# A change to a kernel

A Trainium2 kernel in Tile for eight cores. Each change is traced through the code before it is run; then its result is given, and at the end why.

## The inputs

From the reference program:

~~~python
D_MODEL = 1024
BATCH = 1
SEQ = 512
DEPTH = 1
HEAD_DIM = 64
N_HEADS = D_MODEL // HEAD_DIM
SWA_Q_HEADS = 3 * N_HEADS // 8
NSA_Q_HEADS = SWA_Q_HEADS
FOX_HEADS = N_HEADS - SWA_Q_HEADS - NSA_Q_HEADS
KV_HEADS = 2
GQA_GROUP = SWA_Q_HEADS // KV_HEADS
Q_BLOCK = 128
SWA_WINDOW = 128
CMP_BLOCK = 32
CMP_STRIDE = 16
SEL_BLOCK = 64
SEL_TOP_N = 8
NSA_WINDOW = 512
SEL_Q_CHUNK = 32
SEL_FORCE = 1.0e4
FORGET_BIAS_INIT = 3.0
N_EXPERTS = 32
TOP_K = 4
D_EXPERT = D_MODEL
SWIGLU_LIMIT = 7.0
SWIGLU_ALPHA = 1.702
MOE_BLOCK = 128
LN_EPS = 1e-5
FOX_W = FOX_HEADS * HEAD_DIM
SWA_QW = SWA_Q_HEADS * HEAD_DIM
NSA_QW = NSA_Q_HEADS * HEAD_DIM
KV_W = KV_HEADS * HEAD_DIM
COL_SIZES = (FOX_W, FOX_W, FOX_W, FOX_HEADS,
             SWA_QW, KV_W, KV_W,
             NSA_QW, KV_W, KV_W, KV_W, KV_W, KV_W, KV_W, 3 * NSA_Q_HEADS)
N_IN_COLS = sum(COL_SIZES)
FOX_F_OFFSET = 3 * FOX_W
kernel_name = "hybrid_fox_swa_nsa_moe_deepnorm"
_drawn_inputs = setup_float32
def setup_float32(seed: int = 0) -> dict:
    key = jax.random.key(0)
    ks = jax.random.split(key, 18)
    beta = (8.0 * DEPTH) ** -0.25
    L, D = DEPTH, D_MODEL
    def nrm(k, shape, scale):
        return scale * jax.random.normal(k, shape, jnp.float32)
    x = nrm(ks[0], (BATCH, SEQ, D), 1.0)
    w_in = nrm(ks[1], (L, D, N_IN_COLS), D ** -0.5)
    b_in = nrm(ks[2], (L, N_IN_COLS), 0.01).at[:, FOX_F_OFFSET:FOX_F_OFFSET + FOX_HEADS].add(FORGET_BIAS_INIT)
    sinks = nrm(ks[3], (L, SWA_Q_HEADS), 0.5)
    cmp_pe = nrm(ks[4], (L, 2, CMP_BLOCK, HEAD_DIM), 0.02)
    cmp_w1 = nrm(ks[5], (L, 2, CMP_BLOCK * HEAD_DIM, HEAD_DIM), (CMP_BLOCK * HEAD_DIM) ** -0.5)
    cmp_w2 = nrm(ks[6], (L, 2, HEAD_DIM, HEAD_DIM), HEAD_DIM ** -0.5)
    w_out = nrm(ks[7], (L, D, D), beta * D ** -0.5)
    ln1_g = 1.0 + nrm(ks[8], (L, D), 0.02)
    ln1_b = nrm(ks[9], (L, D), 0.02)
    router_w = nrm(ks[10], (L, D, N_EXPERTS), D ** -0.5)
    router_b = nrm(ks[11], (L, N_EXPERTS), 0.01)
    w_gate_up = nrm(ks[12], (L, N_EXPERTS, D, 2 * D_EXPERT), D ** -0.5)
    b_gate_up = nrm(ks[13], (L, N_EXPERTS, 2 * D_EXPERT), 0.01)
    w_down = nrm(ks[14], (L, N_EXPERTS, D_EXPERT, D), beta * D_EXPERT ** -0.5)
    b_down = nrm(ks[15], (L, N_EXPERTS, D), 0.01)
    ln2_g = 1.0 + nrm(ks[16], (L, D), 0.02)
    ln2_b = nrm(ks[17], (L, D), 0.02)
    return {"x": x, "w_in": w_in, "b_in": b_in, "sinks": sinks,
            "cmp_pe": cmp_pe, "cmp_w1": cmp_w1, "cmp_w2": cmp_w2, "w_out": w_out,
            "ln1_g": ln1_g, "ln1_b": ln1_b, "router_w": router_w, "router_b": router_b,
            "w_gate_up": w_gate_up, "b_gate_up": b_gate_up, "w_down": w_down,
            "b_down": b_down, "ln2_g": ln2_g, "ln2_b": ln2_b}
def setup_float32(seed=0):
    import zlib
    import numpy as np
    out = dict(_drawn_inputs(seed))
    spreads = {}
    factors = {'sinks': 4.712,
     'cmp_pe': 8.0,
     'router_b': 3.604,
     'b_gate_up': 8.0,
     'b_down': 8.0,
     'ln2_g': 2.858,
     'ln2_b': 2.874}
    for name, (base, spread) in spreads.items():
        noise = np.random.default_rng([zlib.crc32(name.encode()), seed]).standard_normal(out[name].shape)
        drawn = base * np.exp(spread * noise) if base else spread * noise
        out[name] = jnp.asarray(drawn.astype(out[name].dtype))
    for name, factor in factors.items():
        out[name] = (out[name] * factor).astype(out[name].dtype)
    return out
def setup_inputs():
    return {k: jnp.asarray(v).astype(jnp.bfloat16) for k, v in setup_float32(0).items()}
~~~

## The kernel

This version passes the check below. Parts that the changes do not touch are left out, as marked.

~~~python
import numpy as np
import ml_dtypes
from contextlib import ExitStack
import concourse.bass as bass
from concourse import mybir
from concourse.replica_groups import PhysicalAddress, get_dma_mask_from_physical, logical_to_physical_core_id
BF = mybir.dt.bfloat16
F32 = mybir.dt.float32
ALU = mybir.AluOpType
ACTF = mybir.ActivationFunctionType
AX = mybir.AxisListType
C = 96
ALPHA = 2.0 ** 0.25
NEG = -1.0e30
GROUPS = [list(range(8))]
DBG = False
NF = 11 + 128
NJ = 3
def input_shard_spec():
    ax = ("core_a", "core_b", "hbm")
    return {
        "w_gate_up": (None, ax, None, None),
        "w_down": (None, ax, None, None),
        "b_gate_up": (None, ax, None),
        "b_down": (None, ax, None),
    }
def _tables():
# ... lines 28 to 39 left out
    for r in range(8):
        b, g = r // 2, r % 2
        fox = r < 2
        h = r - 2
        lo = 1.0 if h % 2 == 0 else 0.0
        pf[r, :, 0] = 1.0 if fox else lo
        pf[r, :, 1] = 0.0 if fox else 1.0 - lo
        pf[r, :, 2] = 0.0 if fox else lo
        pf[r, :, 3] = 1.0 if fox else 1.0 - lo
        pf[r, :, 4] = 1.0 if fox else 0.0
        pf[r, :, 5] = 0.0 if fox else 1.0
        sl = 0.0 if fox else ns[h]
        pf[r, :, 6] = sl
        pf[r, :, 7] = (p >= 31)
# ... lines 54 to 68 left out
def kernel(tc, ins, outs):
# ... lines 70 to 75 left out
    V, A, G_, T, SP = nc.vector, nc.scalar, nc.gpsimd, nc.tensor, nc.sync
# ... lines 77 to 79 left out
    pers = st.enter_context(tc.tile_pool(name="pers", bufs=1))
    cb = pers.tile([128, 5 * 128 + C], BF, name="cb")
    ident, cmask, avgb, triubd, iota1 = (cb[:, 0:128], cb[:, 128:256], cb[:, 384:512], cb[:, 512:640], cb[:, 640:640 + C])
    xg = pers.tile([128, 8, 512], BF, name="xg")
    xgg = pers.tile([128, 8, 32], BF, name="xgg")
    gbT = pers.tile([128, 16], F32, name="gbT")
    bguf = pers.tile([128, 2, 32], F32, name="bguf")
    g1b = pers.tile([128, 2, 512], BF, name="g1b")
    rwg = pers.tile([128, 8, 32], F32, name="rwg")
    cbb = pers.tile([128, 32], F32, name="cbb")
    rz = pers.tile([128, 512], F32, name="rz")
    ones1 = pers.tile([1, 128], BF, name="ones1")
    onesbd = pers.tile([128, 128], BF, name="onesbd")
    idf = pers.tile([128, 128], F32, name="idf")
    avgf = pers.tile([128, 128], F32, name="avgf")
    sgnf = pers.tile([128, 128], F32, name="sgnf")
    epsr = pers.tile([1, 5], F32, name="epsr")
    onef = pers.tile([128, 128], F32, name="onef")
    xgm = pers.tile([128, 8, 32], BF, name="xgm")
    w01 = st.enter_context(tc.tile_pool(name="w01", bufs=1))
    gw, dw = {}, {}
    chunks = []
    def after(i, j):
        tc.add_manual_dep(i.ins, j.ins.name, mybir.DependencyInfo(mybir.DependencyClass.Sync, mybir.DependencyReason.DATA), reason="gate")
    gate_on = []
    def stream(dst, src):
        i = SP.dma_start(out=dst, in_=src)
        if gate_on:
            after(i, gate_on.pop())
        chunks.append(i)
        if len(chunks) > 4:
            tc.add_manual_dep(i.ins, chunks[-5].ins.name,
                              mybir.DependencyInfo(mybir.DependencyClass.Sync, mybir.DependencyReason.DATA), reason="throttle")
    def load_gu(pool, e, name, js=range(8)):
        if e not in gw:
            gw[e] = pool.tile([128, 8, 2048], BF, name=name)
        gt = gw[e]
        src = ins["w_gate_up"][0, e].rearrange("(k p) f -> p k f", p=128)
        for j in js:
            for h in range(2):
                stream(gt[:, j, 1024 * h:1024 * h + 1024].rearrange("p (k f) -> p k f", k=4), src[:, 4 * h:4 * h + 4, 256 * j:256 * j + 256])
    def load_dn(pool, e, name):
        if e not in dw:
            dw[e] = pool.tile([128, 8, 1024], BF, name=name)
        dt_ = dwv(e)
        src = ins["w_down"][0, e].rearrange("(k p) f -> p k f", p=128)
        for c in range(2):
            for n in range(2):
                for h in range(2):
                    f = 512 * n + 256 * c
                    stream(dt_[:, c, 4 * h:4 * h + 4, n, :], src[:, 4 * h:4 * h + 4, f:f + 256])
    def dwv(e):
        return dw[e][:].rearrange("p a b -> p (a b)").rearrange("p (c j n q) -> p c j n q", c=2, j=8, n=2)
    ps = st.enter_context(tc.tile_pool(name="ps", bufs=1, space=bass.MemoryType.PSUM))
    at = ExitStack()
    ap = at.enter_context(tc.tile_pool(name="attn", bufs=1))
    wk = at.enter_context(tc.tile_pool(name="work", bufs=2))
    sm = at.enter_context(tc.tile_pool(name="small", bufs=8))
    def pmm():
        return ps.tile([128, 512], F32, name="mm", bufs=4)
    def ptt(dt_=F32, n=512):
        return ps.tile([128, n], dt_, name="tt", bufs=2)
    def pac():
        return ps.tile([128, 512], F32, name="ac", bufs=2)
    A.preload_act_table_set("natural_log_exp_and_others")
    x_sb = ap.tile([128, 4, 1024], BF, name="x_sb")
    xv = ins["x"][0].rearrange("(i p) d -> p i d", p=128)
    A.dma_start(out=cb[:, 0:128], in_=cb_d[:, 0:128])
# ... lines 148 to 156 left out
    def bnd(v, lo, hi):
        return v.with_bounds(min_val=lo, max_val=hi, guaranteed_mod_val=0, out_of_modulus=1)
# ... lines 159 to 171 left out
    wu = ap.tile([128, 8, 387], BF, name="wu")
    bu = ap.tile([1, 387], BF, name="bu")
    brow = ap.tile([1, b_in.shape[1]], BF, name="wo")
    A.dma_start(out=brow[:], in_=b_in[0:1, :])
    A.dma_start(out=cb[:, 128:], in_=cb_d[:, 128:])
    pf = ap.tile([128, NF], F32, name="pf")
    A.dma_start(out=pf[:], in_=pf_d[bass.ds(pid, 1), :, :].rearrange("a p c -> (a p) c"))
    wc = ap.tile([128, 8, 128], BF, name="wc")
    bc = ap.tile([1, 128], BF, name="bc")
    for i in range(2):
        SP.dma_start(out=wc[:, :, 64 * i:64 * i + 64], in_=wv[:, :, bass.ds(coff[i], 64)])
        G_.tensor_copy(out=bc[:, 64 * i:64 * i + 64], in_=brow[:, bass.ds(coff[i], 64)])
    SP.dma_start(out=wu[:, :, 384:387], in_=wv[:, :, bass.ds(fgoff, 3)])
    G_.tensor_copy(out=bu[:, 384:387], in_=brow[:, bass.ds(fgoff, 3)])
    w1 = ap.tile([128, 32, 64], BF, name="w1")
# ... lines 187 to 191 left out
        G_.tensor_copy(out=bu[:, 64 * u:64 * u + 64], in_=brow[:, bass.ds(uoff[u], 64)])
    wj = ap.tile([128, 8, 320], BF, name="wj")
    bj = ap.tile([1, 320], BF, name="bj")
# ... lines 195 to 197 left out
        G_.tensor_copy(out=bj[:, o_:o_ + n], in_=brow[:, bass.ds(jo, n)])
        o_ += n
    JSK, JSV = 192, 256
    pbt = ap.tile([128, 257], BF, name="pbt")
    G_.dma_start(out=pbt[:], in_=pb_d[bass.ds(pid, 1), :, :].rearrange("a p c -> (a p) c"))
    pe_sb = ap.tile([32, 2, 64], BF, name="pe_sb")
    G_.dma_start(out=pe_sb[:], in_=ins["cmp_pe"][0].rearrange("i p d -> p i d"))
    w2 = ap.tile([128, 64], BF, name="w2")
    G_.dma_start(out=w2[:], in_=ins["cmp_w2"][0].rearrange("i a b -> (i a) b"))
    snk = ap.tile([128, 3], BF, name="snk")
    G_.dma_start(out=snk[:], in_=ins["sinks"][0:1, bass.ds(bnd(grp * 3, 0, 3), 3)].to_broadcast([128, 3]))
    xo = ap.tile([128, 512], BF, name="xo")
    for n in range(2):
        SP.dma_start(out=xo[64 * n:64 * n + 64, :], in_=ins["x"][0, bass.ds(bnd(pid * 64, 0, 448), 64), 512 * n:512 * n + 512])
    bgr = ap.tile([32, 256], BF, name="bgr")
    G_.dma_start(out=bgr[:], in_=ins["b_gate_up"][0].rearrange("e (j c) -> (e j) c", c=256))
    gbr = ap.tile([16, 128], BF, name="gbr")
    G_.dma_start(out=gbr[0:8, :], in_=ins["ln1_g"][0].rearrange("(k p) -> k p", p=128))
    G_.dma_start(out=gbr[8:16, :], in_=ins["ln1_b"][0].rearrange("(k p) -> k p", p=128))
    rb = ap.tile([1, 32], BF, name="rb")
    G_.dma_start(out=rb[:], in_=ins["router_b"][0:1, :])
    rw = ap.tile([128, 8, 32], BF, name="rw")
    SP.dma_start(out=rw[:], in_=ins["router_w"][0].rearrange("(k p) e -> p k e", p=128))
    wo = ap.tile([128, 8, 1024], BF, name="wo")
# ... lines 222 to 232 left out
    wz = pers.tile([128, 512], BF, name="wz")
    V.memset(wz[:], 0.0)
    def warm(n):
        w_ = pmm()
        for _ in range(n):
            T.matmul(w_[:], lhsT=wz[:, 0:128], rhs=wz[:], start=True, stop=True)
    V.memset(ones1[:], 1.0)
    tu = ap.tile([128, 512], BF, name="tu")
# ... lines 241 to 244 left out
    V.tensor_copy(out=tu[:, 0:128], in_=cb[:, 256:384])
    a2j = ap.tile([128, 8, 2, 64], BF, name="a2j")
    G_.memset(a2j[:], 0.0)
    G_.tensor_copy(out=idf[:], in_=ident)
    G_.tensor_copy(out=avgf[:], in_=avgb)
    G_.memset(sgnf[0:64, :], 1.0)
    G_.memset(sgnf[64:128, :], -1.0)
    G_.tensor_tensor(out=sgnf[:], in0=sgnf[:], in1=avgf[:], op=ALU.mult)
# ... lines 253 to 255 left out
    idah = ap.tile([128, 2, 128], BF, name="idah")
    idaf = ap.tile([128, 128], F32, name="idaf")
    G_.tensor_scalar(out=idaf[:], in0=idf[:], scalar1=ALPHA, scalar2=None, op0=ALU.mult)
    G_.tensor_copy(out=idah[:, 0, :], in_=idaf[:])
    G_.tensor_tensor(out=idah[:, 1, :], in0=idaf[:], in1=idah[:, 0, :], op=ALU.subtract)
    man = at.enter_context(tc.manual_schedule(engines={mybir.EngineType.PE}))
    warm(5)
    xT = ap.tile([128, 8, 512], BF, name="xT")
# ... lines 264 to 268 left out
        V.tensor_copy(out=xT[:, 0:4, i * 128:i * 128 + 128], in_=tpv[:, 0:4, :])
        A.copy(xT[:, 4:8, i * 128:i * 128 + 128], tpv[:, 4:8, :])
        warm(1)
    kk = [ap.tile([128, 16, 32], BF, name=f"kk{h}") for h in range(2)]
# ... lines 273 to 275 left out
        V.tensor_copy(out=kk[h][:, :, 31:32], in_=tpp[:, 16 * h:16 * h + 16].unsqueeze(2))
    xw = ap.tile([128, 8, 256], BF, name="xw")
    V.tensor_copy(out=xw[:, :, 128:256], in_=xT[:, :, bass.ds(bnd(blk * 128, 0, 384), 128)])
    V.tensor_copy(out=xw[:, :, 0:128], in_=xT[:, :, bass.ds(bnd(pblk * 128, 0, 256), 128)])
    a2u = ap.tile([128, 8, 64], BF, name="a2u")
    a2ud = ap.tile([128, 8, 64], BF, name="a2ud")
    P = {}
    def unit_a(i):
# ... lines 284 to 292 left out
        for u in range(2):
            s_ = ss[u]
            sb = wk.tile([128, 512], F32, name="sb")
            mx = sm.tile([128, 1], F32, name="mx")
            V.tensor_tensor_reduce(out=sb[:, 0:nk], in0=s_[:, 0:nk], in1=bias[u][:, 0:nk], scale=-1.0,
                                   scalar=3.0e38, op0=ALU.add, op1=ALU.min, accum_out=mx[:])
            p_ = wk.tile([128, nk], BF, name=f"p_{i}", bufs=2)
            su = sm.tile([128, 1], F32, name="su")
            A.activation(p_[:], sb[:, 0:nk], ACTF.Exp, bias=mx[:], scale=-1.0, accum_out=su[:])
            P[i, u] = [p_, su]
    def unit_b(i):
        nk = 128 * (i + 1)
        for u in range(2):
            p_, su = P[i, u]
            dg = wk.tile([128, 128], BF, name="dg", bufs=4)
# ... lines 308 to 313 left out
            pb = wk.tile([128, 512], BF, name="pb", bufs=4)
# ... lines 315 to 319 left out
    def unit_c(i):
        o_ps = pac()
        T.matmul(o_ps[:, 0:128], lhsT=vc[:], rhs=pct[:, 128 * i:128 * i + 128], start=True, stop=False)
        for u in range(2):
            for j in range(i + 1):
                T.matmul(o_ps[:, 0:128], lhsT=VZ[u][:, j, :], rhs=P[i, u][2][:, j * 128:j * 128 + 128],
                         start=False, stop=(u == 1 and j == i))
        return V.tensor_copy(out=a2u[:, 2 * i:2 * i + 2, :], in_=o_ps[:, 0:128].rearrange("p (a b) -> p a b", a=2))
    cp = pmm()
# ... lines 329 to 332 left out
    bcu = ap.tile([128, 3], F32, name="bcu")
    V.tensor_copy(out=bcu[:, 2:3], in_=bcp[:, 2:3])
    cpv = cp[:].rearrange("p (m q) -> p q m", q=16)
    A.activation(kk[0][:, :, 0:31], cpv[:, :, 0:31], ACTF.Identity, bias=bcu[:, 2:3])
    V.tensor_scalar(out=kk[1][:, :, 0:31], in0=cpv[:, :, 1:32], scalar1=bcu[:, 2:3], scalar2=None, op0=ALU.add)
    fg = ap.tile([128, 4, 3], F32, name="fg")
    VZ = [ap.tile([128, 4, 128], BF, name=f"VZ{u}") for u in range(2)]
# ... lines 340 to 353 left out
        V.tensor_copy(out=fg[:, 2 * jj:2 * jj + 2, :], in_=vpv[:, :, 128:131])
# ... lines 355 to 358 left out
    ab = ap.tile([128, 12], F32, name="ab")
# ... lines 360 to 363 left out
    fm = ap.tile([128, 12], F32, name="fm")
    V.tensor_scalar(out=fm[:], in0=fgf, scalar1=-1.0, scalar2=0.0, op0=ALU.mult, op1=ALU.max)
    V.tensor_tensor(out=fm[:], in0=fm[:], in1=ab[:], op=ALU.add)
    V.tensor_scalar(out=fm[:], in0=fm[:], scalar1=pf[:, 4:5], scalar2=pf[:, 6:7], op0=ALU.mult, op1=ALU.add)
    fh = ap.tile([128, 2, 12], BF, name="fh")
    V.tensor_copy(out=fh[:, 0, :], in_=fm[:])
    V.tensor_tensor(out=fh[:, 1, :], in0=fm[:], in1=fh[:, 0, :], op=ALU.subtract)
    QT = ap.tile([128, 512], BF, name="QT")
    KT = ap.tile([128, 512], BF, name="KT")
# ... lines 373 to 377 left out
    V.tensor_copy(out=bcu[:, 0:2], in_=bcp[:, 0:2])
# ... lines 379 to 390 left out
    pec = ap.tile([128, 1], F32, name="pec")
    V.tensor_copy(out=pec[:], in_=up[:, 31:32])
    u_ = ap.tile([128, 32], F32, name="u_")
    V.memset(u_[:, 31:32], 0.0)
    V.tensor_scalar(out=u_[:, 0:31], in0=up[:, 0:31], scalar1=pec[:], scalar2=-9.0, op0=ALU.add, op1=ALU.max)
    q_ = ap.tile([128, 32], F32, name="q_")
    V.tensor_tensor(out=q_[:], in0=u_[:], in1=u_[:], op=ALU.mult)
    V.scalar_tensor_tensor(out=q_[:], in0=q_[:], scalar=1.0 / 0.044715, in1=u_[:], op0=ALU.add, op1=ALU.mult)
    A.activation(q_[:], q_[:], ACTF.Exp, scale=-1.5957691216057308 * 0.044715)
    V.tensor_scalar(out=q_[:], in0=q_[:], scalar1=1.0, scalar2=None, op0=ALU.add)
    V.reciprocal(out=q_[:], in_=q_[:])
    gl = ap.tile([128, 32], BF, name="gl")
    V.tensor_tensor(out=gl[:], in0=q_[:], in1=u_[:], op=ALU.mult)
# ... lines 404 to 408 left out
    ch = ap.tile([128, 2, 12], BF, name="ch")
    V.tensor_copy(out=ch[:, 0, :], in_=cps[:, 0:12])
    V.tensor_tensor(out=ch[:, 1, :], in0=cps[:, 0:12], in1=ch[:, 0, :], op=ALU.subtract)
    V.tensor_scalar(out=QT[:], in0=qp[:], scalar1=bcu[:, 0:1], scalar2=0.125, op0=ALU.add, op1=ALU.mult)
    bias = []
    for u in range(2):
# ... lines 415 to 419 left out
        bt = ap.tile([128, 512], F32, name=f"bias{u}")
        A.copy(bt[:], bp[:])
        bias.append(bt)
    gate = ap.tile([128, 12], F32, name="gate")
    V.tensor_scalar(out=gate[:], in0=fgf, scalar1=-80.0, scalar2=None, op0=ALU.max)
    A.activation(gate[:], gate[:], ACTF.Exp, scale=-1.0)
    V.tensor_scalar(out=gate[:], in0=gate[:], scalar1=1.0, scalar2=None, op0=ALU.add)
    V.reciprocal(out=gate[:], in_=gate[:])
    V.tensor_scalar(out=gate[:], in0=gate[:], scalar1=pf[:, 5:6], scalar2=pf[:, 4:5], op0=ALU.mult, op1=ALU.add)
    gcm = ap.tile([128, 4], F32, name="gcm")
    V.tensor_scalar(out=gcm[:], in0=gate[:, 0:12:3], scalar1=pf[:, 5:6], scalar2=None, op0=ALU.mult)
    V.tensor_tensor(out=gcm[:, 0:1], in0=gcm[:, 0:1], in1=pf[:, 7:8], op=ALU.mult)
# ... lines 432 to 435 left out
    kc = ap.tile([64, 32], BF, name="kc")
    V.tensor_copy(out=kc[:], in_=kvp[0:64, 0:32])
    vc = ap.tile([32, 128], BF, name="vc")
    for h in range(2):
        V.tensor_scalar(out=vc[:, 64 * h:64 * h + 64], in0=kvp[0:32, 64:128], scalar1=pf[0:32, 2 + h:3 + h], scalar2=None, op0=ALU.mult)
    bsw = ap.tile([128, 3, 256], F32, name="bsw")
    for j in range(3):
        G_.tensor_scalar(out=bsw[:, j, :], in0=pbt[:, 0:256], scalar1=pf[:, 8 + j:9 + j], scalar2=None, op0=ALU.mult)
    snkf = ap.tile([128, 4], F32, name="snkf")
    G_.tensor_copy(out=snkf[:, 0:3], in_=snk[:])
    G_.tensor_copy(out=snkf[:, 3:4], in_=pbt[:, 256:257])
# ... lines 447 to 451 left out
    bcj = ap.tile([128, 3], F32, name="bcj")
    V.tensor_copy(out=bcj[:, 0:3:2], in_=bc2[:, 0:3:2])
    V.tensor_copy(out=bcj[0:64, 1:2], in_=bc2[0:64, 1:2])
    qj = ap.tile([128, 2, 128], BF, name="qj")
# ... lines 456 to 466 left out
    scs = ap.tile([128, 4, 32], F32, name="scs")
    V.tensor_tensor(out=scs[:].rearrange("p a b -> p (a b)"), in0=scp[:, 0:128], in1=pf[:, 11:139], op=ALU.add)
    mc = ap.tile([128, 4], F32, name="mc")
    V.reduce_max(out=mc[:], in_=scs[:], axis=AX.X)
    V.tensor_tensor(out=scs[:], in0=scs[:], in1=mc[:].unsqueeze(2).to_broadcast([128, 4, 32]), op=ALU.subtract)
    A.activation(scs[:], scs[:], ACTF.Exp)
    ks = ap.tile([128, 256], BF, name="ks")
# ... lines 474 to 477 left out
    V.tensor_scalar(out=ks[:], in0=pk[:, 0:256], scalar1=bcj[:, 2:3], scalar2=0.125, op0=ALU.add, op1=ALU.mult)
# ... lines 479 to 482 left out
    pcs = ap.tile([128, 4, 32], BF, name="pcs")
    V.tensor_tensor(out=pcs[:], in0=scs[:], in1=mc[:].unsqueeze(2).to_broadcast([128, 4, 32]), op=ALU.mult)
    unit_b(3)
    vs = ap.tile([128, 2, 64], BF, name="vs")
# ... lines 487 to 494 left out
    mxs = ap.tile([128, 3], F32, name="mxs")
# ... lines 496 to 505 left out
    pct = ap.tile([32, 512], BF, name="pct")
    V.tensor_copy(out=pct[:], in_=tpc[0:32, 0:512])
    nms = ap.tile([128, 3], F32, name="nms")
    V.tensor_tensor(out=mxs[:], in0=mxs[:], in1=snkf[:, 0:3], op=ALU.max)
    V.tensor_scalar(out=nms[:], in0=mxs[:], scalar1=-1.0, scalar2=None, op0=ALU.mult)
    es = ap.tile([128, 3], F32, name="es")
    V.tensor_tensor(out=es[:], in0=snkf[:, 0:3], in1=nms[:], op=ALU.add)
    psw = ap.tile([128, 3, 256], BF, name="psw")
    sus = ap.tile([128, 3], F32, name="sus")
# ... lines 515 to 523 left out
    for j in range(3):
        dg = ap.tile([128, 128], BF, name=f"dgs{j}")
        V.tensor_scalar(out=dg[:], in0=ident, scalar1=sus[:, j:j + 1], scalar2=None, op0=ALU.mult)
        dgs.append(dg)
    pbs = ap.tile([128, 3, 256], BF, name="pbs")
# ... lines 529 to 546 left out
    a2jd = ap.tile([128, 8, 2, 64], BF, name="a2jd")
# ... lines 548 to 565 left out
    b1Tb = ap.tile([128, 8], BF, name="b1Tb")
    V.tensor_copy(out=b1Tb[:], in_=tb[:, 72:80])
    g1Tb = ap.tile([128, 8], BF, name="g1Tb")
# ... lines 569 to 576 left out
    oo = ap.tile([128, 6, 64], BF, name="oo")
# ... lines 578 to 580 left out
    V.tensor_tensor(out=oo[:, 3:6, :], in0=a2ud[:, 2:8:2, :], in1=a2ud[:, 3:8:2, :], op=ALU.add)
    def oproj(ts, c, last):
        for t in ts:
            l = a2ud[:, t, :] if t < 2 else oo[:, t - 2, :]
            for n in range(2):
                T.matmul(mp[c][64 * n:64 * n + 64, 0:256], lhsT=l, rhs=wo[:, t, 512 * n + 256 * c:512 * n + 256 * c + 256],
                         start=False, stop=(last and t == ts[-1]))
# ... lines 588 to 594 left out
    cbs = ap.tile([128, 32], F32, name="cbs")
# ... lines 596 to 602 left out
    mp_ = mo.enter_context(tc.tile_pool(name="moe", bufs=1))
    mw = mo.enter_context(tc.tile_pool(name="moew", bufs=2))
    mo.enter_context(tc.manual_schedule(engines={mybir.EngineType.PE, mybir.EngineType.DVE, mybir.EngineType.Activation, mybir.EngineType.SP}))
    z = rz
    znT = pers.tile([128, 4, 128], F32, name="znT")
    s6 = pers.tile([128, 2, 6], F32, name="s6x")
    def ln_stats2(pst, s6):
        mv = pers.tile([128, 2], F32, name="mv")
        V.bn_aggr(out=mv[:], in_=s6[:].rearrange("p a b -> p (a b)"))
        T.matmul(pst[:, 0:2], lhsT=avgf[:], rhs=mv[:], start=False, stop=True)
        ps2 = pmm()
        T.matmul(ps2[:, 2:3], lhsT=sgnf[:], rhs=mv[:, 0:1], start=True, stop=True)
        ms = pers.tile([128, 4], F32, name="ms")
        A.activation(ms[:, 2:3], ps2[:, 2:3], ACTF.Square)
        V.tensor_copy(out=ms[:, 0:1], in_=pst[:, 0:1])
        A.activation(ms[:, 3:4], pst[:, 1:2], ACTF.Ln, bias=ms[:, 2:3])
        last = A.activation(ms[:, 1:2], ms[:, 3:4], ACTF.Exp, scale=-0.5)
        return ms, last
# ... lines 621 to 639 left out
    lg = pers.tile([128, 32], F32, name="lg")
    V.scalar_tensor_tensor(out=lg[:], in0=lp[:, 0:32], scalar=ms[:, 1:2], in1=cbb[:], op0=ALU.mult, op1=ALU.add)
    m8 = pers.tile([128, 8], F32, name="m8")
    V.max(out=m8[:], in_=lg[:])
    mk = pers.tile([128, 32], BF, name="mk")
# ... lines 645 to 648 left out
    pl = pers.tile([128, 512], BF, name="pl")
# ... lines 650 to 653 left out
    nm = pers.tile([128, 1], F32, name="nm")
    V.tensor_scalar(out=nm[:], in0=m8[:, 0:1], scalar1=-1.0, scalar2=None, op0=ALU.mult)
    accr = mp_.tile([128, 2, 8, 256], BF, name="accr")
# ... lines 657 to 659 left out
    ex = pers.tile([128, 32], F32, name="ex")
    ex_i = A.activation(ex[:], lg[:], ACTF.Exp, bias=nm[:])
    gs_ = pers.tile([128, 1], F32, name="gs_")
    V.scalar_tensor_tensor(out=ex[:], in0=lg[:], scalar=m8[:, 3:4], in1=ex[:], op0=ALU.is_ge, op1=ALU.mult, accum_out=gs_[:])
    V.reciprocal(out=gs_[:], in_=gs_[:])
    pg_ = pers.tile([128, 32], BF, name="pg_")
    gate_on.append(V.tensor_scalar(out=pg_[:], in0=ex[:], scalar1=gs_[:], scalar2=None, op0=ALU.mult))
    with tc.collective(replica_groups=GROUPS, shared_outs=[xgg[:]], sems=1, stream="agg") as cc:
        cc.remote_dma_broadcast_einops(xgg[:], pg_[:], remote_sem=cc.sems[0], repeat="R p c -> S p R c")
        cc.wait_inc(cc.sems[0], 16, acquire=[xgg[:]])
    def preload(name, after):
        A.preload_act_table_set(name)
    preload("silu_and_others", ex_i)
    dmy = mp_.tile([128, 2], F32, name="dmy")
    V.memset(dmy[:, 0:1], 0.0)
    A.copy(dmy[:, 1:2], dmy[:, 0:1])
    def pgt(dt_=F32, n=512):
        return ps.tile([128, n], dt_, name="tt", bufs=2)
    def pgu(dt_=F32, n=512):
        return ps.tile([128, n], dt_, name="mm", bufs=4)
    load_gu(w01, 1, "gw1", range(NJ, 5))
    ys = {}
    def new_y(e, fall_=None):
        ys[e] = mp_.tile([C + 1, 1024], BF, name=f"y{e}")[:] if e < 3 else fall_[0:C + 1, 6, 0:1024]
        G_.dma_start(out=ys[e][C:C + 1, :].rearrange("p (c n q) -> p c n q", c=2, n=2), in_=ins["b_down"][0, e:e + 1, :].rearrange("p (n c q) -> p c n q", c=2, n=2))
    for e in range(3):
        new_y(e)
    gow = pers.tile([128, 8, 4], BF, name="gow")
    msk = pers.tile([128, 8, 4], BF, name="msk")
# ... lines 689 to 691 left out
    mskf = msk[:].rearrange("p a b -> p (a b)")
    T.matmul(pp[:, 0:32], lhsT=triubd[:], rhs=mskf, start=True, stop=False)
    for j in range(7):
        T.matmul(pp[:, 4 * j + 4:32].rearrange("p (a b) -> p a b", b=4), lhsT=onesbd[:],
                 rhs=msk[:, j:j + 1, :].to_broadcast([128, 7 - j, 4]), start=False, stop=(j == 6))
    G_.tensor_copy(out=gow[:], in_=xgg[:, :, bass.ds(bnd(pid * 4, 0, 28), 4)])
    pos = pers.tile([128, 8, 4], BF, name="pos")
    V.scalar_tensor_tensor(out=pos[:].rearrange("p a b -> p (a b)"), in0=pp[:, 0:32], scalar=1.0,
                           in1=mskf, op0=ALU.add, op1=ALU.mult)
    posf = mp_.tile([128, 8, 4], F32, name="posf")
# ... lines 702 to 704 left out
    cntp = pgt()
    T.matmul(cntp[0:1, 0:32], lhsT=onesbd[0:64, 0:1], rhs=mskf[0:64], start=True, stop=True)
    cnt = pers.tile([1, 8], F32, name="cnt")
    cnti = pers.tile([1, 8], mybir.dt.int32, name="cnti")
# ... lines 709 to 713 left out
    def onehot(e, src=None):
        oh[e] = mw.tile([128, 8, C + 1], BF, name="oh")
        V.tensor_tensor(out=oh[e][:, :, 0:C], in0=iota1.unsqueeze(1).to_broadcast([128, 8, C]),
                        in1=(pos[:, :, e:e + 1] if src is None else src[:]).to_broadcast([128, 8, C]), op=ALU.is_equal)
        G_.memset(oh[e][0:64, :, C:C + 1], 1.0 if src is None else 0.0)
    def gates(e, src=None):
        return G_.tensor_tensor(out=oh[e][0:64], in0=oh[e][0:64], in1=(gow[0:64, :, e:e + 1] if src is None else src[0:64]).to_broadcast([64, 8, C + 1]), op=ALU.mult)
    def prep(e, slot=None):
        tq = pgu(BF, 1024)
        for i in range(8):
            T.transpose(tq[0:C + 1, i * 64:i * 64 + 64], oh[e][0:64, i, :], ident[0:64, 0:64])
        t_ = ohT[0] if slot is not None else mp_.tile([C + 1, 512], BF, name=f"ohT{e}")
        V.tensor_copy(out=t_[:].rearrange("p (h i t) -> p i h t", h=2, i=8), in_=tq[0:C + 1, 0:512].rearrange("p (i h t) -> p i h t", i=8, h=2))
        ohT[e] = t_
    got = mp_.tile([128, 2, 8, 256], BF, name="got")
    def gather(e, xs=None):
        if xs is None:
            xs = mw.tile([128, 8, C], BF, name="xs")
# ... lines 732 to 742 left out
    def gateup(e, mid=None, groups=(4, 4)):
        xs = xss[e]
        hT = mw.tile([128, 8, C], BF, name="hT")
        j = 0
        for gi, ng in enumerate(groups):
            if gi == 1 and mid is not None:
                mid()
            gt = mw.tile([128, 4, C], BF, name="gtt")
            ut = mw.tile([128, 4, C], BF, name="utt")
            j0 = j
            for q in range(ng):
                pg = pgu()
                for t_ in range(2):
                    for k in range(8):
                        T.matmul(pg[:, t_ * C:t_ * C + C], lhsT=gw[e][:, j, 256 * k + t_:256 * k + 256:2], rhs=xs[:, k, :],
                                 start=(k == 0), stop=(k == 7))
                for t_, sb_ in enumerate((gt, ut)):
                    V.tensor_scalar(out=sb_[:, q, :], in0=pg[:, t_ * C:t_ * C + C], scalar1=bguf[:, t_, 8 * e + j:8 * e + j + 1],
                                    scalar2=(7.0 if t_ == 0 else -7.0), op0=ALU.add, op1=(ALU.min if t_ == 0 else ALU.max))
                j += 1
            gt, ut = gt[:, 0:ng, :], ut[:, 0:ng, :]
            last = A.activation(gt, gt, ACTF.Silu, scale=1.702)
            V.tensor_scalar(out=ut, in0=ut, scalar1=7.0, scalar2=1.0, op0=ALU.min, op1=ALU.add)
            V.scalar_tensor_tensor(out=hT[:, j0:j, :], in0=gt, scalar=1.0 / 1.702, in1=ut, op0=ALU.mult, op1=ALU.mult)
        return hT, last
    def down(e, hT, c):
        py = down_mm(e, hT, c, range(8))
        down_ev(e, c, py)
    def down_mm(e, hT, c, js, py=None):
        if py is None:
            py = ps.tile([128, 512], F32, name="ac", bufs=2)
        for j in js:
            w = dwv(e)[:, c, j, :, :]
            for g in range(3):
                T.matmul(py[32 * g:32 * g + 32, 0:384].rearrange("p (n q) -> p n q", n=2), lhsT=hT[:, j, 32 * g:32 * g + 32], rhs=w[:, :, 0:192],
                         start=(j == 0), stop=(j == 7))
            for g in range(3):
                T.matmul(py[96:128, 128 * g:128 * g + 128].rearrange("p (n q) -> p n q", n=2), lhsT=hT[:, j, 32 * g:32 * g + 32], rhs=w[:, :, 192:256],
                         start=(j == 0 and g == 0), stop=(j == 7 and g == 2))
        return py
    def down_ev(e, c, py, one=None):
        y = ys[e].rearrange("p (c n q) -> p c n q", c=2, n=2)
        def cp(eng, out, in_):
            A.copy(out, in_) if eng is A else V.tensor_copy(out=out, in_=in_)
        cp(V if (e, c) == (3, 1) else A, y[0:C, c, :, 0:192], py[0:C, 0:384].rearrange("p (n q) -> p n q", n=2))
        for g in range(3):
            cp(A if (e, c) == (3, 0) else V, y[32 * g:32 * g + 32, c, :, 192:256], py[96:128, 128 * g:128 * g + 128].rearrange("p (n q) -> p n q", n=2))
    def combine(es, S, h, dst, start, stop=True):
        for q, e in enumerate(es):
            for Q in range(4):
                c0 = 512 * (Q % 2) + 256 * (Q // 2)
                T.matmul(dst[32 * Q:32 * Q + 32, :], lhsT=ohT[e][:, 256 * h + 32 * S:256 * h + 32 * S + 32], rhs=ys[e][:, c0:c0 + 256],
                         start=(start and q == 0), stop=(stop and q == len(es) - 1))
    def combine_half(es, h, dst, on_act, add=False):
        for S in range(0, 8, 2):
            pz = pgu()
            av = dst[:, h, S:S + 2, :].rearrange("p a b -> p (a b)")
            for s2 in range(2):
                combine(es, S + s2, h, pz[:, 256 * s2:256 * s2 + 256], s2 == 0, s2 == 1)
            if add:
                V.tensor_tensor(out=av, in0=av, in1=pz[:], op=ALU.add)
            elif S in on_act:
                A.copy(av, pz[:])
            else:
                V.tensor_copy(out=av, in_=pz[:])
    def mid(e):
        onehot(e + 1)
    def spill():
        with tc.If(over > C):
# ... lines 812 to 817 left out
            xsb = mw.tile([128, 8, C], BF, name="xs")
            h_ = mw.tile([128, 8, C], BF, name="hT")
            gt = mw.tile([128, 4, C], BF, name="gtt")
            ut = mw.tile([128, 4, C], BF, name="utt")
            ge_ = mp_.tile([128, 8, 1], BF, name="ge_")
            be_ = mp_.tile([128, 2, 8], F32, name="be_")
            rem = mp_.tile([1, 8], F32, name="rem")
            mx = mp_.tile([1, 8], F32, name="mx")
            ix = mp_.tile([1, 8], mybir.dt.uint32, name="ix")
# ... lines 827 to 837 left out
            with tc.For_i(0, nc.values_load(cnti[0:1, 5:6], min_val=1, max_val=20), 1):
# ... lines 839 to 853 left out
                for n in range(2):
# ... lines 855 to 858 left out
                    V.tensor_copy(out=xt[:, 512 * n:512 * n + 512], in_=gq[0:C, :])
                tq = pgu(BF, 1024)
                for q in range(8):
                    T.transpose(tq[:, q * C:q * C + C], xt[:, q * 128:q * 128 + 128], ident[0:C, 0:C])
                V.tensor_copy(out=xsb[:].rearrange("p a b -> p (a b)"), in_=tq[:, 0:8 * C])
                V.tensor_tensor(out=oh_[0:64], in0=oh_[0:64], in1=ge_[0:64].to_broadcast([64, 8, C + 1]), op=ALU.mult)
                tq = pgu(BF, 1024)
                for i in range(8):
                    T.transpose(tq[0:C + 1, i * 64:i * 64 + 64], oh_[0:64, i, :], ident[0:64, 0:64])
                V.tensor_copy(out=t_.rearrange("p (h i t) -> p i h t", h=2, i=8), in_=tq[0:C + 1, 0:512].rearrange("p (i h t) -> p i h t", i=8, h=2))
                with tc.For_i(0, 8, 1) as j:
                    pg = pgu()
                    for t2 in range(2):
                        for k in range(8):
                            T.matmul(pg[:, t2 * C:t2 * C + C], lhsT=gv[:, k, bass.ds(j, 1), t2, :], rhs=xsb[:, k, :],
                                     start=(k == 0), stop=(k == 7))
                    for t2, sb_ in enumerate((gt, ut)):
                        V.tensor_scalar(out=sb_[:, 0, :], in0=pg[:, t2 * C:t2 * C + C], scalar1=be_[:, t2, bass.ds(j, 1)],
                                        scalar2=(7.0 if t2 == 0 else -7.0), op0=ALU.add, op1=(ALU.min if t2 == 0 else ALU.max))
                    A.activation(gt[:, 1, :], gt[:, 0, :], ACTF.Silu, scale=1.702)
                    V.tensor_scalar(out=ut[:, 1, :], in0=ut[:, 0, :], scalar1=7.0, scalar2=1.0, op0=ALU.min, op1=ALU.add)
                    V.scalar_tensor_tensor(out=h_[:, bass.ds(j, 1), :], in0=gt[:, 1:2, :], scalar=1.0 / 1.702, in1=ut[:, 1:2, :], op0=ALU.mult, op1=ALU.mult)
                for c in range(2):
                    py = pac()
                    for j in range(8):
                        T.matmul(py[0:C, :].rearrange("p (n q) -> p n q", n=2), lhsT=h_[:, j, :], rhs=dv[:, j, c, :, :], start=(j == 0), stop=(j == 7))
                    V.tensor_copy(out=yv[0:C, c], in_=py[0:C, :].rearrange("p (n q) -> p n q", n=2))
                with tc.For_i(0, 16, 1) as S:
                    pz = pgu()
                    V.tensor_copy(out=ts_, in_=t_[:, bass.ds(S * 32, 32)])
                    for Q in range(4):
                        T.matmul(pz[32 * Q:32 * Q + 32, 0:256], lhsT=ts_, rhs=yv[:, Q % 2, Q // 2, :], start=True, stop=True)
                    av = accr[:].rearrange("p h S q -> p (h S) q")[:, bass.ds(S, 1), :]
                    V.tensor_tensor(out=av, in0=av, in1=pz[:, 0:256].unsqueeze(1), op=ALU.add)
    onehot(0)
    warm(5)
    over = nc.values_load(cnti[0:1, 4:5], min_val=0, max_val=512)
    gw[2] = mp_.tile([128, 8, 2048], BF, name="gw2")
    dw[2] = mp_.tile([128, 8, 1024], BF, name="dw2")
# ... lines 898 to 908 left out
    for e in range(4):
        if e == 1:
            load_gu(w01, 3, "gw0")
            load_dn(w01, 3, "dw0")
            g2b = mp_.tile([128, 2, 256], BF, name="g2b")
            for Q in range(4):
                SP.dma_start(out=g2b[32 * Q:32 * Q + 32, 0, :], in_=ins["ln2_g"][0:1, 256 * Q:256 * Q + 256].to_broadcast([32, 256]))
                SP.dma_start(out=g2b[32 * Q:32 * Q + 32, 1, :], in_=ins["ln2_b"][0:1, 256 * Q:256 * Q + 256].to_broadcast([32, 256]))
        hT, last = gateup(e, (lambda: mid(e)) if 0 < e < 3 else None, (4, 4) if e < 3 else (4, 2, 2))
        if e == 0:
            prep(0)
            G_.tensor_copy(out=g1b[:, 0, :], in_=rz[:])
            G_.tensor_tensor(out=g1b[:, 1, :], in0=rz[:], in1=g1b[:, 0, :], op=ALU.subtract)
            quad = pers.tile([128, 128], F32, name="quad")
            qv = quad[:].rearrange("p (a b) -> p a b", a=4)
            G_.tensor_tensor(out=qv, in0=avgf[:, 0:32].unsqueeze(1).to_broadcast([128, 4, 32]), in1=avgf[:, 32:64].unsqueeze(1).to_broadcast([128, 4, 32]), op=ALU.add)
            G_.tensor_scalar(out=quad[:], in0=quad[:], scalar1=0.5, scalar2=None, op0=ALU.mult)
            sgn3 = pers.tile([128, 3], F32, name="sgn3")
            G_.memset(sgn3[:], 1.0)
# ... lines 928 to 930 left out
        if e == 1:
            fall_ = w01.tile([128, 8, 2048], BF, name="gw1")
            new_y(3, fall_)
        if e < 3:
            gather(e + 1)
            gated = gates(e + 1)
            for c in range(2):
                down(e, hT, c)
            prep(e + 1)
        if e == 2:
            for h in range(2):
                combine_half([0, 1, 2], h, accr, (), True)
    got3, acc3 = (fall_[:, 2 * i:2 * i + 2, :].rearrange("p c (R q) -> p c R q", R=8) for i in range(1, 3))
    fall = fall_[:, 0:2, :].rearrange("p c (R q) -> p c R q", R=8)
    after(G_.memset(fall, 0.0), gated)
# ... lines 946 to 948 left out
        for c in range(2):
            cc.remote_dma_broadcast_einops(got[:, c], accr[:, c], remote_sem=cc.sems[0], rearrange="R p S q -> S p R q")
        cc.wait_inc(cc.sems[0], 32, acquire=[got[:]])
    preload("natural_log_exp_and_others", last)
    pr = [pgt() for c in range(2)]
    def sum8(h, src, stop):
        for R in range(8):
            T.matmul(pr[h][:, 0:256], lhsT=ident, rhs=src[:, h, R, :], start=False, stop=(stop and R == 7))
    py = [down_mm(3, hT, 0, range(6))]
    py.append(down_mm(3, hT, 1, range(4)))
    for c, j0 in ((0, 6), (1, 4)):
        down_mm(3, hT, c, range(j0, 8), py[c])
        down_ev(3, c, py[c])
    for h in range(2):
        for k in range(2):
            for Q in range(4):
                T.matmul(pr[h][32 * Q:32 * Q + 32, 0:256], lhsT=ident[:, 64 * (Q // 2) + 32 * h:64 * (Q // 2) + 32 * h + 32],
                         rhs=g1b[:, k, 256 * (Q % 2):256 * (Q % 2) + 256], start=(k == 0), stop=False)
    pst, mvs, mss = {}, {}, {}
    def stats_a(h):
        V.bn_stats(out=s6[:, h, :], in_=pr[h][:, 0:256])
        mv = mvs[h] = pers.tile([128, 5], F32, name=f"mvh{h}")
        V.bn_aggr(out=mv[:, 0:2], in_=s6[:, h, :])
        V.tensor_scalar(out=mv[:, 2:5], in0=sgn3[:], scalar1=mv[:, 0:1], scalar2=None, op0=ALU.mult)
        T.matmul(pst[h][:, 0:5], lhsT=quad[:], rhs=mv[:], start=False, stop=True)
    def stats_b(h):
        ms_ = mss[h] = pers.tile([128, 12], F32, name=f"msh{h}")
        V.tensor_copy(out=ms_[:, 0:5], in_=pst[h][:, 0:5])
        A.activation(ms_[:, 8:11], ms_[:, 2:5], ACTF.Square, accum_out=ms_[:, 5:6])
        A.activation(ms_[:, 6:7], ms_[:, 1:2], ACTF.Ln, bias=ms_[:, 5:6])
        A.activation(ms_[:, 7:8], ms_[:, 6:7], ACTF.Exp, scale=-0.5)
    def centre(h):
        V.scalar_tensor_tensor(out=rz[:, 256 * h:256 * h + 256], in0=pr[h][:, 0:256], scalar=mss[h][:, 0:1], in1=g2b[:, 0, :], op0=ALU.subtract, op1=ALU.mult)
    fin = mp_.tile([128, 2, 256], BF, name="ohT0")
    def finish(h):
        V.scalar_tensor_tensor(out=fin[:, h, :], in0=rz[:, 256 * h:256 * h + 256], scalar=mss[h][:, 7:8], in1=g2b[:, 1, :], op0=ALU.mult, op1=ALU.add)
    with tc.collective(replica_groups=GROUPS, shared_outs=[got3], sems=2, stream="rs") as cc:
        for h in range(2):
            combine_half([3], h, acc3, ((0, 4), (2, 6))[h])
            cc.remote_dma_broadcast_einops(got3[:, h], acc3[:, h], remote_sem=cc.sems[h], rearrange="R p S q -> S p R q")
        for h in range(2):
            pst[h] = ps.tile([128, 512], F32, name="ac", bufs=2)
            T.matmul(pst[h][:, 0:5], lhsT=onef[0:1, :], rhs=epsr[:], start=True, stop=False)
        for h in range(2):
            sum8(h, got, False)
        for h in range(2):
            cc.wait_inc(cc.sems[h], 16, acquire=[got3[:, h]])
            sum8(h, got3, True)
    stats_a(0)
    stats_a(1)
    stats_b(0)
    centre(0)
    stats_b(1)
    finish(0)
    centre(1)
    finish(1)
    ov = out[0].rearrange("(R h t) (Q q) -> h Q t R q", R=8, h=2, Q=4)
    with tc.collective(replica_groups=GROUPS, shared_outs=[fall], sems=2, stream="fin") as cc:
        for arm in tc.SwitchCoreId([mybir.EngineType.Pool], n=128):
# ... lines 1008 to 1017 left out
    for h in range(2):
        for Q in range(4):
            (SP if Q % 2 == 0 else A).dma_start(out=ov[h, Q], in_=fall[32 * Q:32 * Q + 32, h])
    if DBG:
        for nm_, t_ in (("xg", xg), ("pos", pos), ("accr", accr), ("y0", ys[0]), ("got", got)):
            dd = nc.dram_tensor("dbg_" + nm_, list(t_.shape), t_.dtype)
# ... lines 1024 to 1027 left out
~~~

## The check

Each version is built for the chip and then run in the instruction-level simulator with its race detector on. The run must end, and the outputs must be finite and agree with the reference within bounds. A version can fail by a data race, a semaphore race, a deadlock, NaN or inf, wrong values, a read of memory that it has not written, or a refusal by the build. The simulator fills memory that was never written with NaN and refuses most reads of bytes that still belong to an earlier tile. Tile gives a tile its slot at its first write; tiles of one tag take their slots in the order in which the code first writes them, while other ready work may be reordered; a deadlock over slots is found when the kernel is built.

## Change 1, to the kernel above

~~~diff
--- before.py
+++ after.py
@@ -10,6 +10,7 @@
 ACTF = mybir.ActivationFunctionType
 AX = mybir.AxisListType
 C = 96
+EPS = 1e-5
 ALPHA = 2.0 ** 0.25
 NEG = -1.0e30
 GROUPS = [list(range(8))]
@@ -770,23 +771,24 @@
         down_ev(e, c, py)
     def down_mm(e, hT, c, js, py=None):
         if py is None:
-            py = ps.tile([128, 512], F32, name="ac", bufs=2)
+            py = [ps.tile([128, 512], F32, name="ac", bufs=2)]
+            py.append(pgu() if e == 3 else py[0])
         for j in js:
             w = dwv(e)[:, c, j, :, :]
             for g in range(3):
-                T.matmul(py[32 * g:32 * g + 32, 0:384].rearrange("p (n q) -> p n q", n=2), lhsT=hT[:, j, 32 * g:32 * g + 32], rhs=w[:, :, 0:192],
+                T.matmul(py[0][32 * g:32 * g + 32, 0:384].rearrange("p (n q) -> p n q", n=2), lhsT=hT[:, j, 32 * g:32 * g + 32], rhs=w[:, :, 0:192],
                          start=(j == 0), stop=(j == 7))
             for g in range(3):
-                T.matmul(py[96:128, 128 * g:128 * g + 128].rearrange("p (n q) -> p n q", n=2), lhsT=hT[:, j, 32 * g:32 * g + 32], rhs=w[:, :, 192:256],
+                T.matmul(py[1][96:128, 128 * g:128 * g + 128].rearrange("p (n q) -> p n q", n=2), lhsT=hT[:, j, 32 * g:32 * g + 32], rhs=w[:, :, 192:256],
                          start=(j == 0 and g == 0), stop=(j == 7 and g == 2))
         return py
-    def down_ev(e, c, py, one=None):
+    def down_ev(e, c, py):
         y = ys[e].rearrange("p (c n q) -> p c n q", c=2, n=2)
         def cp(eng, out, in_):
             A.copy(out, in_) if eng is A else V.tensor_copy(out=out, in_=in_)
-        cp(V if (e, c) == (3, 1) else A, y[0:C, c, :, 0:192], py[0:C, 0:384].rearrange("p (n q) -> p n q", n=2))
+        cp(V if e == 3 else A, y[0:C, c, :, 0:192], py[0][0:C, 0:384].rearrange("p (n q) -> p n q", n=2))
         for g in range(3):
-            cp(A if (e, c) == (3, 0) else V, y[32 * g:32 * g + 32, c, :, 192:256], py[96:128, 128 * g:128 * g + 128].rearrange("p (n q) -> p n q", n=2))
+            cp(A if e == 3 else V, y[32 * g:32 * g + 32, c, :, 192:256], py[1][96:128, 128 * g:128 * g + 128].rearrange("p (n q) -> p n q", n=2))
     def combine(es, S, h, dst, start, stop=True):
         for q, e in enumerate(es):
             for Q in range(4):
@@ -949,34 +951,41 @@
         for c in range(2):
             cc.remote_dma_broadcast_einops(got[:, c], accr[:, c], remote_sem=cc.sems[0], rearrange="R p S q -> S p R q")
         cc.wait_inc(cc.sems[0], 32, acquire=[got[:]])
-    preload("natural_log_exp_and_others", last)
     pr = [pgt() for c in range(2)]
-    def sum8(h, src, stop):
+    def sum8(h, src, stop, mid=None):
         for R in range(8):
+            if R == 4 and mid is not None:
+                mid()
             T.matmul(pr[h][:, 0:256], lhsT=ident, rhs=src[:, h, R, :], start=False, stop=(stop and R == 7))
     py = [down_mm(3, hT, 0, range(6))]
     py.append(down_mm(3, hT, 1, range(4)))
     for c, j0 in ((0, 6), (1, 4)):
         down_mm(3, hT, c, range(j0, 8), py[c])
         down_ev(3, c, py[c])
+    pst, mvs = {}, {}
     for h in range(2):
         for k in range(2):
             for Q in range(4):
                 T.matmul(pr[h][32 * Q:32 * Q + 32, 0:256], lhsT=ident[:, 64 * (Q // 2) + 32 * h:64 * (Q // 2) + 32 * h + 32],
                          rhs=g1b[:, k, 256 * (Q % 2):256 * (Q % 2) + 256], start=(k == 0), stop=False)
-    pst, mvs, mss = {}, {}, {}
+        mvs[h] = pers.tile([128, 6], F32, name=f"mvh{h}")
+        G_.memset(mvs[h][:, 5:6], EPS ** 0.5)
+    mss = {}
     def stats_a(h):
         V.bn_stats(out=s6[:, h, :], in_=pr[h][:, 0:256])
-        mv = mvs[h] = pers.tile([128, 5], F32, name=f"mvh{h}")
+        mv = mvs[h]
         V.bn_aggr(out=mv[:, 0:2], in_=s6[:, h, :])
         V.tensor_scalar(out=mv[:, 2:5], in0=sgn3[:], scalar1=mv[:, 0:1], scalar2=None, op0=ALU.mult)
-        T.matmul(pst[h][:, 0:5], lhsT=quad[:], rhs=mv[:], start=False, stop=True)
+    def stats_mm(h):
+        pst[h] = pgu()
+        T.matmul(pst[h][:, 0:6], lhsT=quad[:], rhs=mvs[h][:], start=True, stop=True)
     def stats_b(h):
         ms_ = mss[h] = pers.tile([128, 12], F32, name=f"msh{h}")
-        V.tensor_copy(out=ms_[:, 0:5], in_=pst[h][:, 0:5])
-        A.activation(ms_[:, 8:11], ms_[:, 2:5], ACTF.Square, accum_out=ms_[:, 5:6])
-        A.activation(ms_[:, 6:7], ms_[:, 1:2], ACTF.Ln, bias=ms_[:, 5:6])
-        A.activation(ms_[:, 7:8], ms_[:, 6:7], ACTF.Exp, scale=-0.5)
+        V.tensor_copy(out=ms_[:, 0:6], in_=pst[h][:, 0:6])
+        V.scalar_tensor_tensor(out=ms_[:, 8:12], in0=ms_[:, 2:6], scalar=1.0, in1=ms_[:, 2:6], op0=ALU.mult, op1=ALU.mult, accum_out=ms_[:, 6:7])
+    def stats_c(h):
+        ms_ = mss[h]
+        G_.tensor_scalar(out=ms_[:, 7:8], in0=ms_[:, 6:7], scalar1=ms_[:, 1:2], scalar2=-0.5, op0=ALU.add, op1=ALU.pow)
     def centre(h):
         V.scalar_tensor_tensor(out=rz[:, 256 * h:256 * h + 256], in0=pr[h][:, 0:256], scalar=mss[h][:, 0:1], in1=g2b[:, 0, :], op0=ALU.subtract, op1=ALU.mult)
     fin = mp_.tile([128, 2, 256], BF, name="ohT0")
@@ -987,20 +996,23 @@
             combine_half([3], h, acc3, ((0, 4), (2, 6))[h])
             cc.remote_dma_broadcast_einops(got3[:, h], acc3[:, h], remote_sem=cc.sems[h], rearrange="R p S q -> S p R q")
         for h in range(2):
-            pst[h] = ps.tile([128, 512], F32, name="ac", bufs=2)
-            T.matmul(pst[h][:, 0:5], lhsT=onef[0:1, :], rhs=epsr[:], start=True, stop=False)
-        for h in range(2):
             sum8(h, got, False)
         for h in range(2):
             cc.wait_inc(cc.sems[h], 16, acquire=[got3[:, h]])
-            sum8(h, got3, True)
-    stats_a(0)
-    stats_a(1)
+            if h == 0:
+                sum8(0, got3, True)
+                stats_a(0)
+            else:
+                sum8(1, got3, True, lambda: stats_mm(0))
     stats_b(0)
     centre(0)
+    stats_c(0)
+    stats_a(1)
+    stats_mm(1)
+    finish(0)
     stats_b(1)
-    finish(0)
     centre(1)
+    stats_c(1)
     finish(1)
     ov = out[0].rearrange("(R h t) (Q q) -> h Q t R q", R=8, h=2, Q=4)
     with tc.collective(replica_groups=GROUPS, shared_outs=[fall], sems=2, stream="fin") as cc:
~~~

### Trace

1. The hunks, in order.
 - A module constant `EPS = 1e-5` is added.
 - `down_mm` returns a two-entry list. Entry 0 is an "ac" tile; entry 1 is the same tile for e < 3 and a "mm" tile for e == 3. The [96:128] matmuls go to entry 1.
 - `down_ev` loses `one`, reads the two entries, and for e == 3 gives entry 0 to V and entry 1 to A.
 - `preload("natural_log_exp_and_others", last)` goes, and `sum8` gains `mid`.
 - `mvs[h]` becomes [128, 6], created early, with column 5 set by Pool.
 - `stats_a` loses its matmul; `stats_mm` does it on a "mm" tile with start=True over six columns.
 - `stats_b` replaces three activations by one V instruction, and `stats_c` does a Pool add and pow.
 - The two "ac" tiles for `pst` and their epsr matmuls go, and the tail is reordered.

2. PSUM space. "mm" 4, "tt" 2 and "ac" 2 total 8 banks before and after; no tag or bufs count changes. The Trainium skill gives 8 banks of 2 KiB per partition, so the sum is exact.

3. Could the "mm" tag deadlock? Expert 3's eight `pg` tiles come first, each read by V in `gateup`. The first `down_mm(3, hT, 0, range(6))` then writes one ac and one mm tile, and `down_mm(3, hT, 1, range(4))` a second of each. Two mm slots are held, two are free. On PE the remaining j (6..7, then 4..7) follow, needing no new slot. `down_ev` then reads both pairs. The eight `pz` tiles come after: with a slot rotation the first two find the free slots, and the third needs the evacuation of c=0's entry 1, an A copy that precedes every `combine_half` copy in A's order. Last come `pst[0]` and `pst[1]`, after all `pz` were copied. Every wait points backwards.

4. Are the accumulation flags right in the split bank? At j=0, g=0, start=True clears quadrant 3 of the new bank. At g=1 and g=2 start=False writes columns 128:256 and 256:384, whose bits are clear, so they overwrite. At j=3 the bits are set and the sums add; j=7, g=2 stops. For c=0 the call is cut at 6, with `py[c]` passed back as the same list, so j=6 continues in the same tiles. Entry 0 receives only quadrants 0 to 2, each with its own start at j=0. Nothing clears a foreign sum.

5. Who reads the split tiles? V reads `py[0][0:C, 0:384]` while A reads `py[1][96:128, ...]`. They are different banks for e == 3, so the PSUM_COLLISION of the Trainium skill's PSUM page cannot arise between them. For e < 3 they are different quadrants of one bank. The y columns written, 0:192 and 192:256, are disjoint, and C=96 rows equals 3 times 32. All three g copies are complete. No printed caller passes `one`.

6. Removing the table load: does any later A instruction need another set? After expert 3's Silu, the printed A work is `A.copy` in `down_ev` and `combine_half`, plus DMA starts. The skill's ScalarE page says copy sits in every set as filler. Square, Ln and Exp of the old `stats_b` are gone. The lines 1008 to 1017 are left out and cannot be inspected.

7. Is every column of `mvs[h]` written before `stats_mm`? Column 5 comes from `G_.memset(mvs[h][:, 5:6], EPS ** 0.5)`, columns 0:2 from `bn_aggr`, columns 2:5 from the sgn3 product. The matmul reads `mvs[h][:]`, six columns, and Tile tracks the Pool and V writers. The names mvh0 and mvh1 are separate tags, so the early Pool write takes a free slot. `pst[0]` is made within `sum8(1, got3, True, ...)` at R=4, after `stats_a(0)` in code; `pst[1]` after `stats_a(1)`.

8. Does that matmul disturb `pr[1]`'s open sum? It targets a "mm" bank, whereas pr is "tt". Its start=True clears only its own bank. PE waits there for `stats_a(0)`, which needs `pr[0]`, stopped at R=7 of `sum8(0, got3, True)`. No later PE work feeds it. V's `stats_a(0)` comes before `stats_b(0)`. No cycle.

9. The arithmetic. `quad` is half the sum of two avgf column blocks, repeated four times. The exact avgf contents lie in the omitted `_tables`, but the old code used the same matrix to average column 0 into the mean, so it must average a constant to itself. Column 5 therefore returns sqrt(1e-5), about 0.00316. The squares of columns 2:6, summed, give the three contrast squares plus 1e-5. The old path seeded epsilon through epsr, one matmul now absent, so epsilon enters once. Column 6 plus column 1 is positive, and pow -0.5 gives the same inverse deviation as exp(-0.5 ln). The sgn3 lines 928 to 930 are left out but unchanged.

10. Operands of the V instruction: in0 and in1 are `ms_[:, 2:6]`, out is `ms_[:, 8:12]`, four wide in a 12-column tile, accumulator in column 6. All are fp32 SBUF at partition 0, and the copy 0:6 writes the inputs first. The gs_ line uses the same form, and the normalisation that follows needs the accumulator to be a sum written without a seed. Semantics agree.

11. Operands of the Pool instruction: input, pointer scalar and output are columns 6, 1 and 7 of an SBUF tile, so no PSUM touches Pool. Column 6 comes from V and column 1 from the V copy. Pool with a pointer scalar and op0 appears in the bsw lines. Whether Pool takes pow is something the Trainium skill does not say; it remains open, without evidence of refusal.

12. Tail order. `centre(0)` needs `mss[0]` from `stats_b(0)`. `finish(0)` needs column 7 from Pool and rz from `centre(0)`. `stats_b(1)`, `centre(1)`, `stats_c(1)` and `finish(1)` repeat it. V waits at `finish(0)` for a Pool instruction whose inputs V has already written. `wait_inc` on each sem still expects 16 and stands before its `got3[:, h]` reads; the got additions remain before them.

13. Weighing. No certain fault appears. The riskiest new access is the six-column read of `mvs[h]` with Pool's column, closed by `G_.memset(mvs[h][:, 5:6], EPS ** 0.5)` standing before the collective. The residual doubt is Pool's pow at the build. The forecast is a pass.

Verdict before the run: it passes the check (chance of passing: 82 in 100).

### Result

The version was refused by the build.

~~~text
AssertionError: tensor_scalar on nc.gpsimd: op0=add and op1=pow must each be one of bypass, add, subtract, mult, max, min, is_equal, is_gt, is_ge, is_le, is_lt, the Pool engine's TENSOR_SCALAR op set (neuron-cc: NCC_IXCG966 "Instruction engine check failed (Pool)"; a bit-vector op pair is a Vector-engine-only form there, NCC_IBIR766). not_equal and the bit-vector ops run on nc.vector.tensor_scalar; divide, pow, mod and abs_max on neither engine's tensor_scalar
~~~

## Trying a fix

The message names `tensor_scalar` on `nc.gpsimd` with op0=add and op1=pow: add is in Pool's list, pow is not, and pow is on neither engine's `tensor_scalar`. Change 1 brought in the only printed such pair, in `stats_c`; steps 11 and 13 left it as a doubt. Moving the line to `V` would therefore not help. The repair must supply (column 6 + column 1) to the power -0.5 in column 7. The old pair can do so: `Ln`, here with column 1 as bias, then `Exp` with scale -0.5. Column 8, a square already summed into column 6, can hold the logarithm. Both functions need their table set after expert 3's `Silu`, so the removed `preload` returns at its place; its removal rested on pow. The squares stay on `V`, and the split banks and the new order stay.

~~~diff
--- before.py
+++ after.py
@@ -952,4 +952,5 @@
             cc.remote_dma_broadcast_einops(got[:, c], accr[:, c], remote_sem=cc.sems[0], rearrange="R p S q -> S p R q")
         cc.wait_inc(cc.sems[0], 32, acquire=[got[:]])
+    preload("natural_log_exp_and_others", last)
     pr = [pgt() for c in range(2)]
     def sum8(h, src, stop, mid=None):
@@ -986,5 +987,6 @@
     def stats_c(h):
         ms_ = mss[h]
-        G_.tensor_scalar(out=ms_[:, 7:8], in0=ms_[:, 6:7], scalar1=ms_[:, 1:2], scalar2=-0.5, op0=ALU.add, op1=ALU.pow)
+        A.activation(ms_[:, 8:9], ms_[:, 6:7], ACTF.Ln, bias=ms_[:, 1:2])
+        A.activation(ms_[:, 7:8], ms_[:, 8:9], ACTF.Exp, scale=-0.5)
     def centre(h):
         V.scalar_tensor_tensor(out=rz[:, 256 * h:256 * h + 256], in0=pr[h][:, 0:256], scalar=mss[h][:, 0:1], in1=g2b[:, 0, :], op0=ALU.subtract, op1=ALU.mult)
~~~

No printed `tensor_scalar` holds pow any more. `Ln` reads columns that `V` wrote earlier in code, `Exp` reads the column that `Ln` wrote, and `finish` reads column 7 later, so no wait turns back. Column 8 is rewritten only after the squares, which Tile orders. No tile or bank is added. What remains is a fault of change 1 that the build refusal hid, in the split `py` tiles or the moved statistics; the flags and slots recount cleanly, so a pass is likely. Chance of passing: 85 in 100.

The patched version passed the check.

The run confirms that the patch cures the refusal: the whole check passes, though the patched version was not run on a chip. It gives up two parts of the change, the removed table load and the root on Pool; the sum of squares on V, the split banks and the new order stay. `Ln` could also write column 7 itself, as column 8 is only scratch. The returned `preload` was not tested alone, so its need is not proven.

## Why change 1 failed

The op set of Pool's `tensor_scalar` decides the case: each of its two ops must be in that set, and the rule comes from the message. Before the change the old `stats_b` formed the root on A, by `Ln` and then `Exp` with scale -0.5, after `preload("natural_log_exp_and_others", last)`. No power was asked of Pool or V, so the lines never met the rule.

On a chip. The build refuses this version, so no program exists and nothing reaches a chip.

The trace in hindsight. Step 11 reached the place and left it open, "without evidence of refusal". Its support, "Pool with a pointer scalar and op0 appears in the bsw lines", tests only the scalar; that line uses `op0=ALU.mult` alone. Every printed `G_.tensor_scalar` of the kernel before the change (`idaf`, `bsw`, `quad`) uses `mult`, and `pow` occurs nowhere in its printed lines. The new op had no precedent on that engine, which called for a forecast well below 82. Step 13 named Pool's pow as the residual doubt and still forecast a pass, which the build refuted.

Step 10 takes the `gs_` line as "the same form", but that line's ops are `is_ge` and `mult`, so the form was matched only in part. The patched version keeps this V instruction and passes.

To carry over. When a change moves arithmetic to Pool's `tensor_scalar`, check each of op0 and op1 against that engine's op set, separately from operand memory and scalar form; here `pow` is outside the set on Pool and, by the message, on V as well.
